# A change to a kernel

A Trainium2 kernel in raw Bass. Each change is traced through the code before it is run; then its result is given, and at the end why.

## The inputs

From the reference program:

~~~python
D_MODEL = 1024
BATCH = 1
SEQ = 512
DEPTH = 2
MEM_LEN = 256
NORM_EPS = 1e-6
RWKV_HEADS = 8
RWKV_HEAD_DIM = 64
RWKV_WIDTH = RWKV_HEADS * RWKV_HEAD_DIM
DECAY_LORA = 64
ICLR_LORA = 64
GATE_LORA = 128
RWKV_IN = 3 * RWKV_WIDTH + 2 * DECAY_LORA + 2 * ICLR_LORA + GATE_LORA
RWKV_SPLITS = [RWKV_WIDTH, 2 * RWKV_WIDTH, 3 * RWKV_WIDTH,
               3 * RWKV_WIDTH + 2 * DECAY_LORA,
               3 * RWKV_WIDTH + 2 * DECAY_LORA + 2 * ICLR_LORA]
SGU_WIDTH = D_MODEL // 2
SGU_GROUPS = 4
SGU_GROUP_DIM = SGU_WIDTH // SGU_GROUPS
SGU_CHUNK = 128
AB_IN = RWKV_IN + 2 * SGU_WIDTH
AB_OUT = RWKV_WIDTH + SGU_WIDTH
DIFF_HEADS = 8
DIFF_HEAD_DIM = 64
DIFF_V_DIM = 2 * DIFF_HEAD_DIM
DIFF_QK_WIDTH = DIFF_HEADS * 2 * DIFF_HEAD_DIM
DIFF_V_WIDTH = DIFF_HEADS * DIFF_V_DIM
DIFF_IN = 2 * DIFF_QK_WIDTH + DIFF_V_WIDTH
Q_BLOCK = 128
CROSS_HEADS = 4
CROSS_HEAD_DIM = D_MODEL // CROSS_HEADS
D_FF = 2816
CONV_WIDTH = 3
N_EVEN = (DEPTH + 1) // 2
N_ODD = DEPTH // 2
~~~

The reference program's inputs, by name, type and shape:

~~~text
x: float32 [1, 512, 1024]
mem: float32 [1, 256, 1024]
mem_norm: float32 [1024]
mix_norm: float32 [2, 1024]
cross_norm: float32 [2, 1024]
ffn_norm: float32 [2, 1024]
ab_w_in: float32 [1, 1024, 2944]
ab_shift_prev: float32 [1, 1920]
ab_shift_next: float32 [1, 1920]
rwkv_w0: float32 [1, 2, 512]
rwkv_w2: float32 [1, 2, 64, 512]
rwkv_a0: float32 [1, 2, 512]
rwkv_a2: float32 [1, 2, 64, 512]
rwkv_g2: float32 [1, 128, 512]
rwkv_k_k: float32 [1, 512]
rwkv_k_a: float32 [1, 512]
rwkv_r_k: float32 [1, 8, 64]
rwkv_out_gain: float32 [1, 8, 64]
sgu_v_gain: float32 [1, 512]
sgu_w_s: float32 [1, 4, 128, 128]
sgu_b: float32 [1, 4, 128]
ab_w_out: float32 [1, 1024, 1024]
diff_w_in: float32 [1, 1024, 3072]
diff_q_gain: float32 [1, 64]
diff_k_gain: float32 [1, 64]
diff_lambda_q1: float32 [1, 64]
diff_lambda_k1: float32 [1, 64]
diff_lambda_q2: float32 [1, 64]
diff_lambda_k2: float32 [1, 64]
diff_out_gain: float32 [1, 128]
diff_w_out: float32 [1, 1024, 1024]
cross_wq: float32 [2, 1024, 1024]
cross_wkv: float32 [2, 1024, 2048]
cross_q_gain: float32 [2, 256]
cross_k_gain: float32 [2, 256]
cross_wo: float32 [2, 1024, 1024]
ffn_w_up: float32 [2, 1024, 5632]
ffn_conv_w: float32 [2, 3, 5632]
ffn_conv_b: float32 [2, 5632]
ffn_w_down: float32 [2, 2816, 1024]
~~~

## The kernel

This version passes the check below. Parts that the changes do not touch are left out, as marked.

~~~python
import math
import concourse.bass as bass
from concourse import mybir
F32 = mybir.dt.float32
F32R = mybir.dt.float32r
ALU = mybir.AluOpType
ACT = mybir.ActivationFunctionType
AX = mybir.AxisListType
P = 128
D = 1024
DC = D // P
SEQ = 512
# ... lines 13 to 20 left out
CH = 64
NCH = SEQ // CH
# ... lines 23 to 46 left out
MASKS = ["LT", "UT", "UTI", "LTI", "T1f", "T1b", "U1f", "U1b"] + [f"X{d}{j}" for d in "fb" for j in range(2, 7)]
RK = {m: (i * CH, CH) for i, m in enumerate(MASKS)}
RK["bones"] = (len(MASKS) * CH, P)
RK["reset"] = (len(MASKS) * CH + P, SEQ)
RK["ident2"] = (len(MASKS) * CH + P + SEQ, HD)
RK_W = len(MASKS) * CH + P + SEQ + HD
# ... lines 53 to 55 left out
    def sig(self, instruction, by=1):
# ... lines 57 to 59 left out
def build(nc, a, out):
    sems = {}
    def S(name):
        if name not in sems:
            sems[name] = nc.alloc_semaphore(name)
        return sems[name]
# ... lines 66 to 78 left out
    X = sb("X", [P, NT, D], 0)
# ... lines 80 to 102 left out
    names5 = ["GBR", "GKA", "GKR", "AI", "UU"]
    U5 = {n: sb(n, [P, 2, 8, CH], r3 + 4096 * i) for i, n in enumerate(names5)}
    GBR, GKA, GKR, AI, UU = (U5[n] for n in names5)
    TT = sb("TT", [P, 2, 8, CH], r3 + 20480)
    XX = sb("XX", [P, 2, 8, CH], r3 + 24576)
# ... lines 108 to 161 left out
    PS = nc.alloc_psum_tensor("PS", [P, 8, BANK], F32)
# ... lines 163 to 168 left out
    plan, use = [], {}
# ... lines 170 to 173 left out
    def gemm(name, w, groups, k0, k1, nb, late=False):
        widths = [nb] * len(groups) if isinstance(nb, int) else nb
        slabs = list(range(k0, k1, 4))
        order = [(gi, k) for gi in range(len(groups)) for k in slabs]
        if late:
            order = [(gi, k) for k in reversed(slabs) for gi in range(len(groups))]
        g_list = [([], n, sum(widths[:gi])) for gi, n in enumerate(widths)]
        for gi, k in order:
# ... lines 182 to 246 left out
    def split_hi(A, upto):
        while A.split < min(upto, len(plan)):
# ... lines 249 to 252 left out
            A.e.activation(part(WHI[i % 3], i), part(WRAW[i % 2], i), ACT.Copy).then_inc(S("w_hi"), 1)
# ... lines 254 to 261 left out
    def gemm_pe(T, name, hi, lo, tokens_out=True, nt=SEQ, operand=None, beside=None):
        e = T.e
        for i, gi, si in sorted((i, gi, si) for gi, g in enumerate(gemms[name]) for si, (i, _, _) in enumerate(g[0])):
# ... lines 265 to 305 left out
    banks_before, before = {}, {0: None, 4: None}
# ... lines 307 to 321 left out
    def norm_act_back(A, tag, nt, gain, hi, b0=0):
        e = A.e
        for k in range(DC):
            e.wait_ge(*at(tag, "tp", k + 1))
            e.activation(hi(k)[:, 0:nt * P], PS[:, b0 + k % 4, 0:nt * P], ACT.Copy,
# ... lines 327 to 343 left out
    def square_tile_act(A, name, tag):
        def evac(gi, b, n):
            if gi == 1:
# ... lines 347 to 349 left out
                A.e.activation(SQ[:, :], X[:, b, :], ACT.Square, accum_out=SM[:, b:b + 1]).then_inc(sem(tag, "sq"), 1)
# ... lines 351 to 358 left out
    def scale_tile_dve(V, tag, t):
        V.e.wait_ge(*at(tag, "rstd", t + 1))
        V.e.tensor_scalar(XN[:, t, :], X[:, t, :], SM[:, 8 + t:9 + t], None, ALU.mult).then_inc(sem(tag, "xn"), 1)
# ... lines 362 to 385 left out
    def add_residual(V, name):
        def evac(gi, b, n):
            o = X[:, b, gi * 512:gi * 512 + 512]
            V.e.tensor_tensor(o, o, PS[:, bank_base(name, gi) + b, :], ALU.add).then_inc(sem(name, "ev"), 1)
        return evac
    def group_sums_dve(V, tok, sq, t, w, ready=None):
# ... lines 392 to 396 left out
        V.mine(e.tensor_reduce(SM[:, 32 + t * n:32 + t * n + n], sq[:, :].rearrange("p (g w) -> p g w", w=w),
                               AX.X, ALU.add))
# ... lines 399 to 420 left out
    def head_sums_act(A, name, dst, sums):
        def evac(gi, b, n):
# ... lines 423 to 427 left out
            A.e.activation(dst(gi, b), PS[:, b, :], ACT.Copy).then_inc(sem(name, "ev"), 1)
# ... lines 429 to 449 left out
    def turn_split_act(A):
        for k in range(DC):
            A.e.wait_ge(*at("dq", "ttp", k + 1))
            for c in range(2):
                r = slice(DHD * c, DHD * c + DHD)
                i = A.e.activation(QF[r, k, c, :], PS[r, 4 + k % 4, :], ACT.Copy,
                                   scale=COLS[r, COL["diff_q_gain"]:COL["diff_q_gain"] + 1])
            i.then_inc(sem("dq", "tev"), 1)
    def turn_act(A, tag, dst, nt, gain, b0=4):
        for k in range(DC):
            A.e.wait_ge(*at(tag, "ttp", k + 1))
            A.e.activation(dst(k), PS[:, b0 + k % 4, 0:nt * P], ACT.Copy, scale=gain(k))\
# ... lines 462 to 466 left out
    def zf_act(A):
        def evac(gi, b, n):
            c = gi * 4 + b
            A.e.activation(ZS[c][:, :], PS[:, b, :], ACT.Copy, scale=SM[:, 200 + c:201 + c]).then_inc(S("zf_main"), 1)
# ... lines 471 to 485 left out
    def zu_beside_act(A):
        def beside(s):
            if s == 0:
# ... lines 489 to 492 left out
                A.e.activation(WST[:, :, :], PS[:, 4, :].rearrange("p (g q) -> p g q", g=4), ACT.Copy).then_inc(S("wst"), 1)
# ... lines 494 to 539 left out
        prep_tanh_act(e, 0, 0, 6)
        prep_tanh_act(e, 0, 1, 4)
        prep_exp_act(e, 0)
    def rw0_dve(V):
        e = V.e
        e.wait_ge(S("w_lo"), fence)
        prep_sum_dve(V, 0)
        e.wait_ge(*at("zu", "done", 4))
        prep_scale_dve(V, 0)
    def zv_act(A):
        def evac(gi, b, n):
            A.e.activation(VG[:, b, :], PS[:, b, :], ACT.Gelu_apprx_tanh).then_inc(sem("zv", "ev"), 1)
            A.e.wait_ge(*at("zv", "ev", b + 1))
            if b > 0:
                A.e.wait_ge(S("sgu_sq"), b)
            A.e.activation(SQ1[:, :], VG[:, b, :], ACT.Square, accum_out=SM[:, b:b + 1]).then_inc(S("sgu_sq"), 1)
        return evac
    def zv_dve(V):
        e = V.e
        def scale(t):
            e.wait_ge(S("sgu_rstd"), t + 1)
            e.tensor_scalar(VG[:, t, :], VG[:, t, :], SM[:, 8 + t:9 + t], None, ALU.mult).then_inc(S("sgu_vg"), 1)
        def evac(gi, b, n):
            e.wait_ge(S("sgu_sq"), b + 1)
            e.tensor_scalar(SM[:, 4 + b:5 + b], SM[:, b:b + 1], 1.0 / 512, EPS, ALU.mult, ALU.add)\
                .then_inc(S("sgu_var"), 1)
            if b > 0:
                scale(b - 1)
            if b == NT - 1:
                scale(b)
        return evac
    def mix0_act(A):
        e = A.e
        for t in range(NT):
            e.wait_ge(S("rw0_vtp"), t + 1)
            e.activation(VTK[:, t, :], PS[:, 4 + t, :], ACT.Copy).then_inc(S("rw0_vtk"), 1)
        for g in range(SGU_G):
            e.wait_ge(S("sgu_b"), g + 1)
            e.activation(HHI[4 + g][:, :], BT[g % 2][:, :], ACT.Copy).then_inc(S("sgu_hi"), 1)
    def sgu_pool(G):
        for t in range(NT):
            G.e.wait_ge(S("sgu_var"), t + 1)
            G.e.tensor_tensor(SM[:, 8 + t:9 + t], SM[:, 4 + t:5 + t], SM[:, 16:17], ALU.pow).then_inc(S("sgu_rstd"), 1)
    def mix0_dve(V):
        e = V.e
        def low_part(g):
            e.wait_ge(S("sgu_hi"), g + 1)
            e.tensor_tensor(HLO[4 + g][:, :], BT[g % 2][:, :], HHI[4 + g][:, :].bitcast(F32), ALU.subtract)\
                .then_inc(S("sgu_lo"), 1)
        for g in range(SGU_G):
            e.wait_ge(S("sgu_mm"), g + 1)
            if g >= 2:
                e.wait_ge(S("sgu_lo"), g - 1)
            b = BT[g % 2]
            V.mine(e.scalar_tensor_tensor(b[:, :].rearrange("p (n q) -> p n q", n=NT),
                                          PS[:, 4 + g, :].rearrange("p (n q) -> p n q", n=NT), col("sgu_v_gain", g),
                                          SGUB[:, g, :].unsqueeze(1).to_broadcast([P, NT, P]), ALU.mult, ALU.add))
            V.wait_mine()
            e.tensor_tensor(b[:, :], b[:, :], UG[:, g, :], ALU.mult).then_inc(S("sgu_b"), 1)
            if g >= 1:
                low_part(g - 1)
        low_part(SGU_G - 1)
    def mix0_pe(T):
        e = T.e
        e.wait_ge(S("wst"), 1)
        e.wait_ge(S("p_lorafree"), 2)
        for t in range(NT):
            for j in range(NJ):
                mm = e.transpose(PS[:, 4 + t, j * P:j * P + P], ZS[ZV + j][:, t * P:t * P + P], ident)
            mm.then_inc(S("rw0_vtp"), 1)
        e.wait_ge(S("sgu_vg"), NT)
        for g in range(SGU_G):
            e.wait_ge(S("rw0_vtk"), g + 1)
            for n in range(NT):
                mm = e.matmul(PS[:, 4 + g, n * P:n * P + P], VG[:, n, g * P:g * P + P], WST[:, g, :], start=True, stop=True)
            mm.then_inc(S("sgu_mm"), 1)
    LV = 5
    STEPS = NCH - 1
    M_LT, M_UT = ("LT", "UT"), ("UT", "LT")
    M_INC = ("UTI", "LTI")
    M_T1, M_U1 = ("T1f", "T1b"), ("U1f", "U1b")
    def xs(x):
        return slice(CH * x, CH * x + CH)
    def chunk(t, x):
        return slice(t * P + x * CH, t * P + x * CH + CH)
    def banks2(b, c0, n):
        return PS[:, b:b + 2, c0:c0 + n]
    def units(tile):
        return tile.rearrange("p (b t) k -> p b t k", b=2)
    def mask8(name):
        return rk(name).unsqueeze(1).to_broadcast([P, 8, CH])
    def mask24(name):
        return rk(name).unsqueeze(1).unsqueeze(1).to_broadcast([P, 2, NT, CH])
    def lora_pe(e, j, which, b0):
        for d in range(2):
            mm = e.matmul(PS[:, b0 + d, :], WL2[half(d), which, j * P:j * P + P], ZS[ZW + which][half(d), :],
                          start=True, stop=True)
        mm.then_inc(S("p_lora"), 1)
    def gram_pe(T, j):
        e = T.e
        ar = AR[j % 2]
        e.wait_ge(S("p_fm"), j + 1)
        if j > 0:
            e.wait_ge(S("p_rfree"), j)
        for d in range(2):
            for t in range(NT):
                for hh in range(2):
                    for x in range(2):
                        mm = e.matmul(PS[xs(x), 4 + hh, (d * NT + t) * CH:(d * NT + t) * CH + CH],
                                      ar[half(hh), d, 0, chunk(t, x)], BET[half(hh), d, chunk(t, x)], start=True, stop=True)
        mm.then_inc(S("p_a"), 1)
        for l, d, b in ((BET, 0, 6), (BET, 1, 0), (KAP, 0, 4), (KAP, 1, 6)):
            if l is KAP:
                e.wait_ge(S("p_afree" if d == 0 else "p_bfree"), 2 * j + (2 if d == 0 else 1))
            elif j > 0:
                e.wait_ge(S("p_yfree" if d == 0 else "p_pfree"), j)
            for t in range(NT):
                for hh in range(2):
                    for x in range(2):
                        mm = e.matmul(PS[xs(x), b + hh, t * P:t * P + P].rearrange("p (s k) -> p s k", s=2),
                                      l[half(hh), d, chunk(t, x)], ar[half(hh), d, 0:2, chunk(t, x)], start=True, stop=True)
            mm.then_inc(S("p_g"), 1)
    def chain_pe(e, j, i):
        if i == 1:
            e.wait_ge(S("p_pt"), j + 1)
            e.wait_ge(S("p_qfree"), j + 1)
            e.wait_ge(S("p_rt"), j + 1)
            e.wait_ge(S("p_yfree"), j + 1)
        else:
            e.wait_ge(S("c_state"), j * (STEPS - 1) + i - 1)
        o = ((i, i - 1), (NCH - 1 - i, NCH - i))
        if i < STEPS:
            for d in range(2):
                for hh in range(2):
                    mm = e.matmul(PS[half(hh), 4, d * HD:d * HD + HD], PT[half(hh), d, o[d][0], :],
                                  QT[half(hh), d, o[d][1], :], start=True, stop=True)
            mm.then_inc(S("c_mm"), 1)
        if i > 1:
            e.wait_ge(S("c_yfree"), j * STEPS + i - 1)
        for d in range(2):
            slot = d if i < NCH // 2 else 1 - d
            for hh in range(2):
                mm = e.matmul(PS[half(hh), 5, slot * CH:slot * CH + CH], QT[half(hh), d, o[d][1], :],
                              RT[half(hh), d, o[d][0] * CH:o[d][0] * CH + CH], start=True, stop=True)
        mm.then_inc(S("c_y"), 1)
    def chain_dve(e, j, i):
        if i < STEPS:
            e.wait_ge(S("c_mm"), j * (STEPS - 1) + i)
            s = QT[:, :, :, :].rearrange("p d c v -> p (d c) v")[:, i:16 - i:15 - 2 * i, :]
            e.tensor_tensor(s, s, PS[:, 4, 0:2 * HD].rearrange("p (d v) -> p d v", d=2), ALU.add).then_inc(S("c_state"), 1)
        e.wait_ge(S("c_y"), j * STEPS + i)
        lo, hi = min(i, NCH - 1 - i), max(i, NCH - 1 - i)
        y = YL[:, j, :].rearrange("p (c t) -> p c t", t=CH)[:, lo:hi + 1:hi - lo, :]
        e.tensor_tensor(y, y, PS[:, 5, 0:2 * CH].rearrange("p (d t) -> p d t", d=2), ALU.add).then_inc(S("c_yfree"), 1)
    def side_pe(T, j, s):
        e = T.e
        if s == 1:
            e.wait_ge(S("p_gfree"), 2 * (j + 1))
            for d in range(2):
                mm = e.matmul(PS[:, 6, :], rk("bones"), TMP[0][:, d, :], start=(d == 0), stop=(d == 1))
            mm.then_inc(S("p_bonmm"), 1)
        elif s == 2:
            if j + 1 < NJ:
                e.wait_ge(S("p_bonfree"), j + 1)
                lora_pe(e, j + 1, 0, 6)
        elif s == 3:
            if j + 1 < NJ:
                e.wait_ge(S("p_lorafree"), 2 * j + 3)
                lora_pe(e, j + 1, 1, 6)
        elif s == 4:
            if j + 1 < NJ:
                e.wait_ge(S("p_lorafree"), 2 * j + 4)
            else:
                e.wait_ge(S("p_bonfree"), j + 1)
            for d in range(2):
                for t in range(NT):
                    for hh in range(2):
                        mm = e.transpose(PS[:, 6 + hh, (d * NT + t) * HD:(d * NT + t) * HD + HD],
                                         AR[j % 2][half(hh), d, 0, t * P:t * P + P], KC[half(hh), HD * hh:HD * hh + HD])
            mm.then_inc(S("p_tok"), 1)
        elif s in (5, 6):
            e.wait_ge(S("p_tokfree"), 3 * j + s - 4)
            for d in range(2):
                for t in range(NT):
                    mm = e.transpose(PS[:, 6 + d, t * P:t * P + P], (BET, KAP)[s - 5][:, d, t * P:t * P + P], ident)
            mm.then_inc(S("p_tok"), 1)
        elif s == 8:
            e.wait_ge(S("p_tokfree"), 3 * j + 3)
            for d in range(2):
                for u in range(8):
                    hh, t = divmod(u, NT)
                    for x in range(2):
                        mm = e.matmul(PS[xs(x), 6 + d, u * CH:u * CH + CH], GKA[xs(x), d, u, :],
                                      VTK[xs(x), t, j * P + HD * hh:j * P + HD * hh + HD], start=True, stop=True)
                mm.then_inc(S("p_x0"), 1)
    def pair_pe(T, j):
        e = T.e
        gram_pe(T, j)
        for lv in range(LV):
            for d in range(2):
                e.wait_ge(S(f"p_u{d}"), j * (LV + 1) + lv + 1)
                if lv == 0 and d == 0:
                    e.wait_ge(S("p_bfree"), 2 * j + 2)
                if lv == 0 and d == 1 and j > 0:
# ... lines 744 to 751 stand in the diff
                chain_pe(e, j - 1, 2 * lv)
            for d in range(2):
                e.wait_ge(S("p_xm"), 2 * (j * LV + lv) + d + 1)
                if lv == 0:
                    e.wait_ge(S("p_tt"), 2 * j + d + 1)
# ... lines 757 to 772 stand in the diff
                    e.wait_ge(S("p_gfree"), 2 * j + 1)
                chain_pe(e, j - 1, 2 * lv + 1)
        for d in range(2):
            e.wait_ge(S(f"p_u{d}"), (j + 1) * (LV + 1))
            e.wait_ge(S("p_ax"), 2 * j + d + 1)
            for u in range(8):
                for x in range(2):
                    mm = e.matmul(PS[xs(x), 2 * d + u // 4, (u % 4) * P:(u % 4) * P + P], UU[xs(x), d, u, :],
                                  AXT[xs(x), d, u, :], start=True, stop=True)
            mm.then_inc(S("p_wu"), 1)
        def tail(b, col0, d, l, r, first, last):
            for t in range(NT):
                for x in range(2):
                    for hh in range(2):
                        mm = e.matmul(PS[half(hh), b + x, col0 + t * CH:col0 + t * CH + CH], l(d, hh, t, x), r(d, hh, t, x),
                                      start=first == "each" or first == "bank" and t == 0,
                                      stop=last == "each" or last == "bank" and t == NT - 1)
            return mm
        v = lambda d, hh, t, x: VTK[xs(x), t, j * P + HD * hh:j * P + HD * hh + HD]
        w = lambda d, hh, t, x: WU[d][xs(x), hh * NT + t, 0:HD]
        uu = lambda d, hh, t, x: WU[d][xs(x), hh * NT + t, HD:P]
        gbr = lambda d, hh, t, x: GBR[xs(x), d, hh * NT + t, :]
        gkr = lambda d, hh, t, x: GKR[xs(x), d, hh * NT + t, :]
        bp = lambda d, hh, t, x: BPD[xs(x), d, t, HD * hh:HD * hh + HD]
        kp = lambda d, hh, t, x: KPD[xs(x), d, t, HD * hh:HD * hh + HD]
        tail(6, 0, 0, v, gkr, "bank", "")
        tail(6, 0, 1, v, gkr, "", "")
        if j > 0:
            e.wait_ge(S("c_yfree"), j * STEPS)
        for d in range(2):
            e.wait_ge(S("p_wuc"), 2 * j + d + 1)
            mm = tail(4, d * 256, d, w, gbr, "each", "each")
        mm.then_inc(S("p_r"), 1)
        tail(6, 0, 0, uu, gbr, "", "")
        tail(6, 0, 1, uu, gbr, "", "bank").then_inc(S("p_y"), 1)
        tail(0, 0, 0, w, bp, "each", "each")
        tail(0, 256, 1, w, bp, "each", "each").then_inc(S("p_p"), 1)
        for d in range(2):
            for t in range(NT):
                for l, r, first in ((bp, uu, True), (kp, v, False)):
                    for x in range(2):
                        for hh in range(2):
                            mm = e.matmul(PS[half(hh), 2 + x, d * 256 + t * CH:d * 256 + t * CH + CH], l(d, hh, t, x),
                                          r(d, hh, t, x), start=first, stop=not first)
        mm.then_inc(S("p_q"), 1)
    def chain_end_pe(T):
        for i in range(1, NCH):
            chain_pe(T.e, NJ - 1, i)
        T.e.wait_ge(S("c_yfree"), NJ * STEPS)
    def prep_tanh_act(e, j, which, b0):
        if which == 0:
            if j > 0:
                e.wait_ge(S("p_bonmm"), j)
        e.wait_ge(S("p_lora"), 2 * j + which + 1)
        if which == 1 and j > 0:
            e.wait_ge(S("p_fm"), j)
        for d in range(2):
            n = d * NJ + j
            i = e.activation(TMP[which][:, d, :], PS[:, b0 + d, :], ACT.Tanh, scale=0.5,
                             bias=SM[:, 216 + 8 * which + n:217 + 8 * which + n])
        i.then_inc(S("p_lorafree"), 1)
    def prep_exp_act(e, j):
        e.wait_ge(S("p_c"), j + 1)
        e.activation(TMP[3][:, :, :], TMP[3][:, :, :], ACT.Exp).then_inc(S("p_e"), 1)
        e.activation(TMP[0][:, :, :], TMP[2][:, :, :], ACT.Exp).then_inc(S("p_e"), 1)
        e.wait_ge(S("p_e"), 3 * j + 2)
        e.activation(TMP[2][:, :, :], TMP[2][:, :, :], ACT.Exp, scale=-1.0).then_inc(S("p_e"), 1)
    def side_act(A, j, s):
        e = A.e
        if s == 1:
            e.wait_ge(S("p_bonmm"), j + 1)
            e.activation(BON[j][:, :], PS[:, 6, :], ACT.Copy).then_inc(S("p_bonfree"), 1)
        elif s in (2, 3):
            if j + 1 < NJ:
                prep_tanh_act(e, j + 1, s - 2, 6)
        elif s == 4:
            e.wait_ge(S("p_tok"), 3 * j + 1)
            for d in range(2):
                i = e.activation(units(AXT[:, d, :, 0:HD]),
                                 banks2(6, d * 256, 256).rearrange("p b (t k) -> p b t k", k=HD), ACT.Copy)
            i.then_inc(S("p_tokfree"), 1)
        elif s in (5, 6):
            e.wait_ge(S("p_tok"), 3 * j + s - 3)
            for d in range(2):
                i = e.activation((BPD, KPD)[s - 5][:, d, :, :], PS[:, 6 + d, :].rearrange("p (t k) -> p t k", k=P), ACT.Copy)
            i.then_inc(S("p_tokfree"), 1)
        elif s == 7:
            if j + 1 < NJ:
                prep_exp_act(e, j + 1)
        elif s == 8:
            for d in range(2):
                e.wait_ge(S("p_x0"), 2 * j + d + 1)
                e.activation(AXT[:, d, :, HD:P], PS[:, 6 + d, :].rearrange("p (u k) -> p u k", k=HD), ACT.Copy)\
                    .then_inc(S("p_ax"), 1)
    def pair_act(A, j):
        e = A.e
        for lv in range(LV):
            side_act(A, j, 2 * lv)
            for d in range(2):
                e.wait_ge(S(f"p_un{d}"), j * LV + lv + 1)
                e.activation(UU[:, d, :, :], PS[:, 2 * d, :].rearrange("p (u k) -> p u k", k=CH), ACT.Copy)\
                    .then_inc(S(f"p_u{d}"), 1)
                if lv < LV - 1:
                    e.wait_ge(S(f"p_tn{d}"), j * (LV - 1) + lv + 1)
                    e.activation(TT[:, d, :, :], PS[:, 2 * d + 1, :].rearrange("p (u k) -> p u k", k=CH), ACT.Copy)\
                        .then_inc(S(f"p_t{d}"), 1)
            side_act(A, j, 2 * lv + 1)
        for d in range(2):
            e.wait_ge(S("p_wu"), 2 * j + d + 1)
            e.activation(WU[d][:, :, :], PS[:, 2 * d:2 * d + 2, :].rearrange("p b (u k) -> p (b u) k", k=P), ACT.Copy)\
                .then_inc(S("p_wuc"), 1)
        e.wait_ge(S("p_y"), j + 1)
        e.activation(YL[:, j, :].rearrange("p (t x i) -> p t x i", t=NT, x=2),
                     banks2(6, 0, 256).rearrange("p x (t i) -> p t x i", i=CH), ACT.Copy).then_inc(S("p_yfree"), 1)
        e.wait_ge(S("p_q"), j + 1)
        if j > 0:
            e.wait_ge(S("c_y"), j * STEPS)
        for d in range(2):
            i = e.activation(QT[:, d, :, :].rearrange("p (t x) v -> p t x v", x=2),
                             banks2(2, d * 256, 256).rearrange("p x (t v) -> p t x v", v=HD), ACT.Copy)
        i.then_inc(S("p_qfree"), 1)
    def ecl(d, j):
        o = (128 if d == 0 else 64) + j * NCH
        return SM[:, o:o + NCH]
    def prep_sum_dve(V, j):
        e = V.e
        e.wait_ge(S("p_lorafree"), 2 * j + 1)
        V.mine(e.tensor_scalar(TMP[0][:, :, :], TMP[0][:, :, :], -0.5 * DECAY, -0.5 * DECAY, ALU.mult, ALU.add))
        e.wait_ge(S("p_lorafree"), 2 * j + 2)
        V.mine(e.tensor_scalar(TMP[1][:, :, :], TMP[1][:, :, :], 0.5, 0.5, ALU.mult, ALU.add))
        V.wait_mine()
        V.mine(e.tensor_tensor_scan(TMP[2][:, 0, :], rk("reset"), TMP[0][:, 0, :], 0.0, ALU.mult, ALU.add))
        V.mine(e.tensor_tensor_scan(TMP[2][:, 1, ::-1], rk("reset"), TMP[0][:, 1, ::-1], 0.0, ALU.mult, ALU.add))
        V.wait_mine()
        e.tensor_tensor(TMP[3][:, :, :], TMP[2][:, :, :], TMP[0][:, :, :], ALU.subtract).then_inc(S("p_c"), 1)
    def both(ap):
        return ap.unsqueeze(1).to_broadcast([P, 2, SEQ])
    def prep_scale_dve(V, j):
        e = V.e
        r, k, kk, ar = both(ZS[ZR + j][:, :]), both(ZS[ZK + j][:, :]), both(KK[:, j, :]), AR[j % 2]
        e.wait_ge(S("p_e"), 3 * j + 1)
        e.scalar_tensor_tensor(ar[:, :, 0, :], kk, -1.0, TMP[3][:, :, :], ALU.mult, ALU.mult)
        e.wait_ge(S("p_e"), 3 * j + 2)
        V.mine(e.tensor_tensor(ar[:, :, 1, :], r, TMP[0][:, :, :], ALU.mult))
        for d, last in ((0, CH - 1), (1, 0)):
            V.mine(e.tensor_copy(ecl(d, j), TMP[0][:, d, last::CH]))
        e.wait_ge(S("p_e"), 3 * j + 3)
        V.wait_mine()
        V.mine(e.tensor_scalar(TMP[3][:, :, :], TMP[1][:, :, :], col("rwkv_k_a", j), SM[:, 232 + j:233 + j], ALU.mult, ALU.add))
        if j > 0:
            e.wait_ge(S("p_tok"), 3 * j)
        V.mine(e.tensor_tensor(BET[:, :, :], kk, TMP[1][:, :, :], ALU.mult))
        V.wait_mine()
        V.mine(e.tensor_tensor(TMP[3][:, :, :], TMP[3][:, :, :], k, ALU.mult))
        V.wait_mine()
        e.scalar_tensor_tensor(TMP[0][:, :, :], TMP[3][:, :, :], col("rwkv_r_k", j), r, ALU.mult, ALU.mult)
        e.tensor_tensor(BET[:, :, :], BET[:, :, :], TMP[2][:, :, :], ALU.mult)
        e.tensor_tensor(KAP[:, :, :], TMP[3][:, :, :], TMP[2][:, :, :], ALU.mult).then_inc(S("p_fm"), 1)
    def part2(b, s):
        return PS[:, b:b + 2, :].rearrange("p b (t s k) -> p b t s k", s=2, k=CH)[:, :, :, s, :]
    def gram_dve(V, j):
        e = V.e
        e.wait_ge(S("p_a"), j + 1)
        for d in range(2):
            e.tensor_tensor(units(AI[:, d, :, :]), banks2(4, d * 256, 256).rearrange("p b (t k) -> p b t k", k=CH),
                            mask24(M_LT[d]), ALU.mult).then_inc(S("p_afree"), 1)
        for d, b in ((0, 6), (1, 0)):
            e.wait_ge(S("p_g"), 4 * j + d + 1)
            V.mine(e.tensor_tensor(units(UU[:, d, :, :]), part2(b, 0), mask24(M_U1[d]), ALU.mult))
            e.tensor_tensor(units(GBR[:, d, :, :]), part2(b, 1), mask24(M_INC[d]), ALU.mult).then_inc(S("p_bfree"), 1)
        e.wait_ge(S("p_afree"), 2 * j + 2)
        for d in range(2):
            V.mine(e.tensor_tensor(AI[:, d, :, :], AI[:, d, :, :], mask8("ident2"), ALU.add))
            V.wait_mine()
            e.tensor_tensor(UU[:, d, :, :], UU[:, d, :, :], mask8("ident2"), ALU.add).then_inc(S(f"p_u{d}"), 1)
        for d in range(2):
            e.tensor_tensor(TT[:, d, :, :], AI[:, d, :, :], mask8(M_T1[d]), ALU.mult).then_inc(S("p_tt"), 1)
    def gram_k_dve(V, j):
        e = V.e
        for d, b in ((0, 4), (1, 6)):
            e.wait_ge(S("p_g"), 4 * j + d + 3)
            e.tensor_tensor(units(GKA[:, d, :, :]), part2(b, 0), mask24(M_UT[d]), ALU.mult)
            e.tensor_tensor(units(GKR[:, d, :, :]), part2(b, 1), mask24(M_INC[d]), ALU.mult).then_inc(S("p_gfree"), 1)
    def tail_dve(V, j):
        e = V.e
        e.wait_ge(S("p_r"), j + 1)
        for d in range(2):
            i = e.tensor_tensor(RT[:, d, :].rearrange("p (t x i) -> p t x i", t=NT, x=2),
                                banks2(4, d * 256, 256).rearrange("p x (t i) -> p t x i", i=CH),
                                AR[j % 2][:, d, 1, :].rearrange("p (t x i) -> p t x i", t=NT, x=2), ALU.add)
        i.then_inc(S("p_rfree"), 1)
        e.wait_ge(S("p_p"), j + 1)
        for d in range(2):
            i = e.tensor_tensor(PT[:, d, :, :].rearrange("p (t x) v -> p t x v", x=2),
                                banks2(0, d * 256, 256).rearrange("p x (t v) -> p t x v", v=HD),
                                rk("ident2").unsqueeze(1).unsqueeze(1).to_broadcast([P, NT, 2, HD]), ALU.add)
        i.then_inc(S("p_pfree"), 1)
    def decay_dve(V, j):
        e = V.e
        e.wait_ge(S("p_rfree"), j + 1)
        e.wait_ge(S("p_pfree"), j + 1)
        for d, (lo, hi, back) in enumerate(((1, NCH, -1), (0, NCH - 1, 1))):
            prev = ecl(d, j)[:, lo + back:hi + back].unsqueeze(2).to_broadcast([P, NCH - 1, HD])
            p = PT[:, d, lo:hi, :]
            i = e.tensor_tensor(p, p, prev, ALU.mult)
            if d == 1:
                i.then_inc(S("p_pt"), 1)
            r = RT[:, d, lo * CH:hi * CH].rearrange("p (c t) -> p c t", t=CH)
            i = e.tensor_tensor(r, r, prev, ALU.mult)
            if d == 1:
                i.then_inc(S("p_rt"), 1)
    def pair_dve(V, j):
        e = V.e
        gram_dve(V, j)
        for lv in range(LV):
            for d in range(2):
                e.wait_ge(S("p_x"), 2 * (j * LV + lv) + d + 1)
                e.tensor_tensor(XX[:, d, :, :], PS[:, 2 * d, :].rearrange("p (u k) -> p u k", k=CH),
                                mask8(f"X{'fb'[d]}{lv + 2}"), ALU.mult).then_inc(S("p_xm"), 1)
            if lv == 0:
                gram_k_dve(V, j)
                if j > 0:
                    decay_dve(V, j - 1)
            for s in (2 * lv, 2 * lv + 1):
                if j > 0 and 1 <= s <= STEPS:
                    chain_dve(e, j - 1, s)
            if lv == 2 and j + 1 < NJ:
                prep_sum_dve(V, j + 1)
            if lv == 3 and j + 1 < NJ:
                prep_scale_dve(V, j + 1)
        tail_dve(V, j)
    def chain_end_dve(V):
        e = V.e
        e.wait_ge(S("p_yfree"), NJ)
        decay_dve(V, NJ - 1)
        for i in range(1, NCH):
            chain_dve(e, NJ - 1, i)
    def fin_pe(T):
        e = T.e
        for j in range(NJ):
            e.wait_ge(S("f_sq"), j + 1)
            e.matmul(PS[:, j, :], rk("bones"), YQ[j][:, :], start=True, stop=True).then_inc(S("f_mm"), 1)
            e.matmul(PS[:, 4 + j, :], WL2[:, 2, j * P:j * P + P], ZS[ZG][:, :], start=True, stop=True)\
                .then_inc(S("f_mm"), 1)
        e.wait_ge(S("f_norm"), NJ)
        e.wait_ge(S("f_gate"), NJ)
    def fin_act(A):
        e = A.e
        for j in range(NJ):
            e.activation(YQ[j][:, :], YL[:, j, :], ACT.Square).then_inc(S("f_sq"), 1)
        for j in range(NJ):
            e.wait_ge(S("f_mm"), 2 * j + 1)
            e.activation(YQ[4 + j][:, :], PS[:, j, :], ACT.Sqrt, scale=1.0 / HD, bias=SM[:, 25:26])\
                .then_inc(S("f_norm"), 1)
            e.wait_ge(S("f_mm"), 2 * j + 2)
            e.activation(YQ[j][:, :], PS[:, 4 + j, :], ACT.Copy).then_inc(S("f_gate"), 1)
        split_hi(A, fence + 2)
        for j in range(NJ):
            e.wait_ge(S("f_out"), j + 1)
            e.activation(HHI[j][:, :], YQ[4 + j][:, :], ACT.Copy).then_inc(S("f_hi"), 1)
    def fin_dve(V):
        e = V.e
        for j in range(NJ):
            V.mine(e.tensor_tensor(BON[j][:, :], BON[j][:, :], ZS[ZV + j][:, :], ALU.mult))
        for j in range(NJ):
            y = YQ[4 + j]
            e.wait_ge(S("f_norm"), j + 1)
            V.mine(e.reciprocal(y[:, :], y[:, :]))
            V.wait_mine()
            V.mine(e.tensor_tensor(y[:, :], y[:, :], YL[:, j, :], ALU.mult))
            V.wait_mine()
            V.mine(e.scalar_tensor_tensor(y[:, :], y[:, :], col("rwkv_out_gain", j), BON[j][:, :], ALU.mult, ALU.add))
            V.wait_mine()
            e.wait_ge(S("f_gate"), j + 1)
            e.tensor_tensor(y[:, :], y[:, :], YQ[j][:, :], ALU.mult).then_inc(S("f_out"), 1)
            if j == 0:
                split_lo(V, fence + 2)
        for j in range(NJ):
            e.wait_ge(S("f_hi"), j + 1)
            e.tensor_tensor(HLO[j][:, :], YQ[4 + j][:, :], HHI[j][:, :].bitcast(F32), ALU.subtract)\
                .then_inc(S("f_lo"), 1)
    SC = 1.0 / math.sqrt(XD)
    def xattn_pe(T, l):
        e, xa = T.e, f"xa{l}"
        for t in range(NT + 2):
            if t < NT:
                if t >= 2:
                    e.wait_ge(*at(xa, "xe", XH * (t - 1)))
                for h in range(XH):
                    for k in range(2):
                        mm = e.matmul(PS[:, 4 * (t % 2) + h // 2, (h % 2) * MEM:(h % 2) * MEM + MEM],
                                      QFT[:, 2 * h + k, t * P:t * P + P], KFT[:, 2 * h + k, :],
                                      start=(k == 0), stop=(k == 1))
                mm.then_inc(sem(xa, "xl"), 1)
            if 1 <= t <= NT:
                xturn_pe(e, xa, t - 1)
            if t >= 2:
                xout_pe(e, xa, t - 2)
    def xturn_pe(e, xa, t):
        e.wait_ge(*at(xa, "xn", t + 1))
        if t >= 1:
            e.wait_ge(*at(xa, "xpc", 2 * t))
# ... lines 1075 to 1091 left out
    def xattn_act(A, l):
        e, xa = A.e, f"xa{l}"
        for t in range(NT + 2):
# ... lines 1095 to 1100 left out
            if 1 <= t <= NT:
                for hp in range(2):
                    e.wait_ge(*at(xa, "xtp", 2 * (t - 1) + hp + 1))
                    e.activation(PTR[:, 2 * hp:2 * hp + 2, :, (t - 1) * P:t * P],
                                 PS[:, 2 + hp, :].rearrange("p (h k q) -> p h k q", h=2, k=2), ACT.Copy)\
                        .then_inc(sem(xa, "xpc"), 1)
            if t >= 2:
                for q in range(2):
                    e.wait_ge(*at(xa, "xpv", 2 * (t - 2) + q + 1))
                    e.activation(HIS[:, 4 * q:4 * q + 4, (t - 2) * P:(t - 1) * P], xout(q), ACT.Copy)\
                        .then_inc(sem(xa, "xohi"), 1)
    def xattn_dve(V, l):
        e, xa = V.e, f"xa{l}"
        for t in range(NT + 2):
            b = 4 * (t % 2)
            if t < NT:
# ... lines 1117 to 1119 left out
                for q in range(2):
                    V.mine(e.tensor_reduce(SM[:, 32 + b + 2 * q:34 + b + 2 * q],
                                           PS[:, b + q, :].rearrange("p (h k) -> p h k", h=2), AX.X, ALU.max))
# ... lines 1123 to 1139 left out
    def up_act(A, l, h):
        name = f"up{l}{h}"
        def evac(gi, b, n):
# ... lines 1143 to 1152 left out
            else:
                A.e.wait_ge(*at(name, "g", 2 * gi + b - 1))
                A.e.activation(GHI[2 * gi + b - 2][:, :], SG[b - 2][:, :], ACT.Copy).then_inc(sem(name, "hi"), 1)
# ... lines 1156 to 1213 left out
    def dattn_act(A):
        e = A.e
        def copy(m):
# ... lines 1217 to 1219 left out
            e.activation(ATT[m % 2][:, :, :], PS[:, 4 + m % 2, :].rearrange("p (k q) -> p k q", k=NT), ACT.Copy)\
                .then_inc(S("datc"), 1)
        def out(m):
            h, t = divmod(m, NT)
            e.wait_ge(S("dpv"), m + 1)
            e.activation(OTK[:, t, h * P:h * P + P], PS[:, 6 + m % 2, 0:P], ACT.Copy, scale=sx(m, 6))\
                .then_inc(S("dov"), 1)
        def bias(h):
# ... lines 1228 to 1230 left out
            e.activation(BIAS[h % 2][:, :], DIST[:, :], ACT.Copy, scale=-slope / DSC).then_inc(S("dbias"), 1)
# ... lines 1232 to 1305 left out
    def dout_act(A):
        e = A.e
        for k in range(DC):
            e.wait_ge(*at("do", "ttp", k + 1))
            e.activation(HHI[k][:, :], PS[:, 4 + k % 4, :], ACT.Copy, scale=SM[:, 27:28]).then_inc(sem("do", "hi"), 1)
# ... lines 1311 to 1316 left out
    def load_x(e):
        for t in range(NT):
            e.dma_start(X[:, t, :], a["x"][0, t * P:t * P + P, :]).then_inc(S(f"x_in{t}"), 16)
    def load_vectors(e):
# ... lines 1321 to 1323 left out
        for i, tile in enumerate(VEC_TILES):
            row = 0
            for name, rows in tile:
# ... lines 1327 to 1331 left out
                else:
                    if name == "ffn_conv_w":
                        v = src.rearrange("l t (r p) -> (l t r) p", p=P)[(i - 2) * 88:(i - 1) * 88, :]
                    elif name in ("rwkv_r_k", "rwkv_out_gain"):
                        v = src.rearrange("e (r h) n -> (e r) (h n)", h=2)
                    elif name in ("rwkv_w0", "rwkv_a0"):
                        v = src.rearrange("e d (r p) -> (e d r) p", p=P)
                    elif name == "mem_norm":
# ... lines 1340 to 1390 left out
    def lambda_dve(V):
# ... lines 1392 to 1396 left out
        for i in range(2):
            e.tensor_reduce(SM[:, 28 + i:29 + i], LAM[:, P * i:P * i + HD], AX.X, ALU.add).then_inc(S("lam_dot"), 1)
# ... lines 1399 to 1432 left out
    def copy_out(A, name, dst):
        def evac(gi, b, n):
            A.e.activation(dst(gi, b), PS[:, b, :], ACT.Copy).then_inc(sem(name, "ev"), 1)
# ... lines 1436 to 1487 left out
    def scalar_program(A):
        def side(name, evac=None, limit=None, beside=None):
            gemm_side(A, name, split_hi, evac, limit, beside)
        norm_act_front(A, "n0", X, SQ, NT, arrives=True)
# ... lines 1492 to 1495 left out
        side("zf", zf_act(A), fence)
        lambda_act(A)
        side("zu", zu_act(A), fence, zu_beside_act(A))
        rw0_act(A)
        side("zv", zv_act(A), fence)
# ... lines 1501 to 1508 left out
        for l in range(2):
            if l == 1:
                norm_act_back(A, "n1", NT, gcol("mix_norm", 1), hhi, 4)
                side("dk", copy_out(A, "dk", to_tok(TOKK)))
                side("dq", copy_out(A, "dq", to_tok(TOKQ)))
                turn_act(A, "dk", lambda k: KF[:, k, :], NT, lambda k: col("diff_k_gain"))
                side("dv", copy_out(A, "dv", to_tok(VV)))
# ... lines 1516 to 1524 left out
            side(("ab", "do")[l], beside=mem_front)
            norm_act_back(A, f"m{l}", MT, gcol("mem_norm"), mhi, 4 * l)
            A.meet()
            norm_act_front(A, f"nx{l}", X, SQ, NT)
            side(f"kk{l}", head_sums_act(A, f"kk{l}", to_tok(KTOK), 64))
            norm_act_back(A, f"nx{l}", NT, gcol("cross_norm", l), hhi, 4)
            side(f"xq{l}", head_sums_act(A, f"xq{l}", to_tok(QTOK), 32))
            turn_act(A, f"xk{l}", lambda k: KFT[:, k, :], MT, lambda k: col("cross_k_gain", 2 * l + k % 2))
            side(f"kv{l}", copy_out(A, f"kv{l}", to_tok(VMEM)))
# ... lines 1534 to 1536 left out
            side(f"xo{l}", square_tile_act(A, f"xo{l}", f"nf{l}"))
            norm_act_back(A, f"nf{l}", NT, gcol("ffn_norm", l), hhi, 4)
            for h in range(2):
                side(f"up{l}{h}", up_act(A, l, h))
                side(f"dn{l}{h}", square_tile_act(A, "dn01", "n1") if (l, h) == (0, 1) else None)
    def vector_program(V):
        def side(name, evac=None, limit=None, beside=None):
            gemm_side(V, name, split_lo, evac, limit, beside)
        norm_dve_front(V, "n0", X, XN, NT)
# ... lines 1546 to 1550 left out
        side("zf", zf_dve(V), fence)
        lambda_dve(V)
        side("zu", None, fence, zu_beside_dve(V))
        rw0_dve(V)
        side("zv", zv_dve(V), fence)
# ... lines 1556 to 1563 left out
        for l in range(2):
            if l == 1:
# ... lines 1566 to 1568 left out
                side("dk")
                side("dq", beside=group_norm_beside(V, "dk", TOKK, "dk"))
                side("dv", beside=group_norm_beside(V, "dq", TOKQ, "dq"))
# ... lines 1572 to 1581 left out
            side(("ab", "do")[l], add_residual(V, ("ab", "do")[l]), beside=mem_front)
            norm_dve_back(V, f"m{l}", MT, gcol("mem_norm"), mhi, mlo, 4 * l)
            V.meet()
            norm_dve_front(V, f"nx{l}", X, XN, NT)
            side(f"kk{l}")
            norm_dve_back(V, f"nx{l}", NT, gcol("cross_norm", l), hhi, hlo, 4)
            head_norm_dve(V, f"xk{l}", f"kk{l}", KTOK, MT, 32)
            side(f"xq{l}")
            head_norm_dve(V, f"xqn{l}", f"xq{l}", QTOK, NT, 0)
            side(f"kv{l}")
            V.meet()
            xattn_dve(V, l)
            side(f"xo{l}", residual_and_norm_dve(V, f"xo{l}", f"nf{l}"))
            norm_dve_back(V, f"nf{l}", NT, gcol("ffn_norm", l), hhi, hlo, 4)
            for h in range(2):
                side(f"up{l}{h}", up_dve(V, l, h))
                side(f"dn{l}{h}", residual_and_norm_dve(V, "dn01", "n1") if (l, h) == (0, 1)
# ... lines 1599 to 1632 left out
    with block:
# ... lines 1634 to 1649 left out
        def _(e):
# ... lines 1651 to 1661 left out
            for g in range(2):
                for t in range(NT):
                    e.wait_ge(*at("dn11", "ev", NT * g + t + 1))
                    e.dma_start(out[0, t * P:t * P + P, g * 512:g * 512 + 512], X[:, t, g * 512:g * 512 + 512])\
                        .then_inc(S("stored"), 16)
            e.wait_ge(S("stored"), 16 * 2 * NT)
def host_constants():
    import numpy as np
    i = np.arange(P)
    p, f = i[:, None] % CH, i[None, :CH]
# ... lines 1672 to 1674 left out
    for lv in range(2, 7):
        level = same(1 << lv) & ~same(1 << (lv - 1))
        c[f"Xf{lv}"] = (level & (p < f)) | (p == f)
        c[f"Xb{lv}"] = (level & (p > f)) | (p == f)
    p, f = i[:, None], i[None, :]
    c["bones"] = same(HD)
    c["reset"] = np.broadcast_to((np.arange(SEQ) % CH != 0)[None, :], (P, SEQ))
# ... lines 1682 to 1704 left out
~~~

## The check

Each version is built for the chip and then run in the instruction-level simulator with its race detector on. The run must end, and the outputs must be finite and agree with the reference within bounds. A version can fail by a data race, a semaphore race, a deadlock, NaN or inf, wrong values, a read of memory that it has not written, or a refusal by the build. The simulator fills memory that was never written with NaN and refuses most reads of bytes that still belong to an earlier tile. The race detector takes semaphore waits and drains, with what follows from them, as order. Queue order serves between TensorE's matmuls and transposes, except in the row-tile case below; on another engine it does not order a compute instruction's write after an earlier compute instruction's read, whatever the distance. It also counts as data races, when nothing orders them, two engines on one PSUM bank and 32-partition quadrant, reads included; two matmuls from different row tiles of one tiling mode into one bank and quadrant; and two Pool instructions in which different Q7 cores both read or both write the same 16 partitions, the cores being counted from each operand's start partition. A wait on an engine's compute instruction covers its earlier compute instructions. Most reads of SBUF or PSUM bytes last written under another tensor's name are refused, padding included.

## Change 1, to the kernel above

~~~diff
--- before.py
+++ after.py
@@ -744,8 +744,8 @@
                     e.wait_ge(S("p_qfree"), j)
                 for u in range(8):
                     for x in range(2):
-                        mm = e.matmul(PS[xs(x), 2 * d, u * CH:u * CH + CH], AI[xs(x), d, u, :], UU[xs(x), d, u, :],
-                                      start=True, stop=True)
+                        mm = e.matmul(PS[xs(x if lv == 0 else 1 - x), 2 * d, u * CH:u * CH + CH], AI[xs(x), d, u, :],
+                                      UU[xs(x), d, u, :], start=True, stop=True)
                 mm.then_inc(S("p_x"), 1)
             side_pe(T, j, 2 * lv)
             if j > 0 and 1 <= 2 * lv <= STEPS:
@@ -757,16 +757,15 @@
                 else:
                     e.wait_ge(S(f"p_t{d}"), j * (LV - 1) + lv)
                 for u in range(8):
-                    for x in range(2):
-                        mm = e.matmul(PS[xs(x), 2 * d, u * CH:u * CH + CH], TT[xs(x), d, u, :], XX[xs(x), d, u, :],
-                                      start=True, stop=True)
-                mm.then_inc(S(f"p_un{d}"), 1)
+                    for y in range(2):
+                        mm_u = e.matmul(PS[xs(y if lv == 0 else 1 - y), 2 * d, u * CH:u * CH + CH], TT[xs(y), d, u, :],
+                                        XX[xs(y), d, u, :], start=True, stop=True)
+                        if lv < LV - 1:
+                            mm_t = e.matmul(PS[xs(1 - y if lv == 0 else y), 2 * d + 1, u * CH:u * CH + CH], XX[xs(y), d, u, :],
+                                            TT[xs(y), d, u, :], start=True, stop=True)
+                mm_u.then_inc(S(f"p_un{d}"), 1)
                 if lv < LV - 1:
-                    for u in range(8):
-                        for x in range(2):
-                            mm = e.matmul(PS[xs(x), 2 * d + 1, u * CH:u * CH + CH], XX[xs(x), d, u, :], TT[xs(x), d, u, :],
-                                          start=True, stop=True)
-                    mm.then_inc(S(f"p_tn{d}"), 1)
+                    mm_t.then_inc(S(f"p_tn{d}"), 1)
             side_pe(T, j, 2 * lv + 1)
             if j > 0 and 2 * lv + 1 <= STEPS:
                 if lv == 0:
~~~

### Trace

1. The diff, hunk by hunk.
- Hunk 1, X product: the output partitions become `xs(x if lv == 0 else 1 - x)` in bank 2d. Operands `AI[xs(x)]`, `UU[xs(x)]` and the `p_x` increment stay.
- Hunk 2, update products: the two loops (U into bank 2d, T into bank 2d+1) are merged. U goes to `xs(y if lv == 0 else 1 - y)`, T to `xs(1 - y if lv == 0 else y)`. `p_un{d}` moves onto `mm_u`, `p_tn{d}` onto `mm_t`.
- No wait is added or removed. No tile, index width or pool is new.

2. Which half holds which chunk? Call the data straight when half x holds chunk x.
- lv 0: `gram_dve` writes AI, UU and TT straight. X takes row half x to `xs(x)`, so XX is straight. U takes half y to `xs(y)`, so UU stays straight. T takes half y to `xs(1 - y)`, so the ACT copy `TT[:, d, :, :]` from bank 2d+1 leaves TT swapped.
- lv 1: AI and UU are straight, and output `xs(1-x)` puts chunk x in half 1-x, so XX is swapped. U multiplies TT half y (chunk 1-y) by XX half y (chunk 1-y) and writes `xs(1-y)`, so chunk 1-y lands in half 1-y and UU is straight. T writes `xs(y)`, so TT stays swapped.
- lv 2 and 3 repeat lv 1. At lv 4 T is skipped and U again returns UU straight.
Every contraction pairs equal chunks.

3. Is the mask on XX right for swapped halves? `mask8(f"X{'fb'[d]}{lv + 2}")` comes from `p, f = i[:, None] % CH, i[None, :CH]` with CH = 64. Both halves carry the same mask if `same` also goes by these p and f; its body is left out, but level 0 already applies one mask to either chunk of a pair, which are like problems. The direction d stays in the free dimension, so chunk exchange does not mix f and b masks.

4. Do later readers expect straight data? `p_wu` uses `UU[xs(x), d, u, :]` with `AXT[xs(x), d, u, :]`; UU is straight after lv 4. TT is read only in the level loop, and the next pair rewrites it whole in `gram_dve` (`mask8(M_T1[d])` from straight AI). XX is rewritten at each level. AI is never rewritten inside the loop. The values therefore agree.

5. Row tiles within one phase. Operands on 64 partitions give row tile 0 or 64; the rule forbids two row tiles unordered into one bank and quadrant.
- X, lv 0: row 0 to partitions 0-63, row 64 to 64-127. lv 1: crossed. Each quadrant sees one row tile.
- Merged U and T, lv 0: row 0 writes bank 2d low and bank 2d+1 high; row 64 writes bank 2d high and bank 2d+1 low. At lv 1 both patterns flip. The banks differ, so the interleaving never puts two row tiles in one bank and quadrant.

6. Row tiles between phases, where pairing changes. TensorE queue order does not serve here, so a wait is needed each time.
- Bank 2d, U at lv 0 (straight) then X at lv 1 (crossed): `e.wait_ge(S(f"p_u{d}"), j * (LV + 1) + lv + 1)` needs 2 at j = 0. gram gives 1, and the second comes from the ACT copy after `p_un{d}` = 1. The increment sits on the last `mm_u`, which covers the earlier ones, both row tiles.
- X at lv 1 then U at lv 1: same pairing, and `p_xm` orders them after the DVE read too.
- Bank 2d+1, T at lv 0 (crossed) then T at lv 1 (straight): `p_t{d}` at `j * (LV - 1) + lv` = 1 comes from the ACT copy of that bank after `p_tn{d}` = 1.
- Bank 2d, lv 4 U (crossed) then `p_wu` (straight): `p_u{d}` reaches `(j + 1) * (LV + 1)` = 6 only after the last UU copy.
- Bank 2d+1, lv 3 T is straight, as `p_wu` is, and `p_t{d}` = 4 was waited at lv 4.

7. First use of banks 1 and 3 in a pair. Gram with BET, d = 1 writes banks 0 and 1, bank 1 from row half 1 into both output halves. T at lv 0, d = 0 now sends row 0 to bank 1's high half. `p_bfree` at 2j+2 was waited before the d = 0 X product, and that increment follows the DVE reads of both banks. Bank 3 with j > 0: the old Q product is copied before `p_qfree`, waited at d = 1. For j = 0 the `zv` tiles come before: `sgu_vg` = NT in `mix0_pe` follows `sgu_var`, `sgu_sq` and the `zv` evacuation. These are closed by waits, not queue order.

8. Does the earlier `p_un{d}` release something still in use? The final order per d is ..., U(7,0), T(7,0), U(7,1), T(7,1). `p_un{d}` fires at U(7,1) while T(7,1) may run. ACT then reads bank 2d and writes UU. T(7,1) reads XX and TT and writes bank 2d+1, so bank and buffers are disjoint. TT is overwritten by ACT only after `p_tn{d}`, on T(7,1), the last reader of TT. XX is overwritten after `p_x` of the next level, on a later TensorE instruction whose completion covers T.

9. Counts. `p_un{d}` gets one increment per level: ACT waits `j * LV + lv + 1`, so 1 to 5, then 6 to 10 for j = 1. `p_tn{d}` gets four per pair, against `j * (LV - 1) + lv + 1`. At lv 4 `mm_t` keeps an old value but the guarded increment does not use it. ACT waits U first, then T, and TensorE issues both without waiting between, so no cycle forms.

10. Legality. Row half and output half already differ in `gram_pe`: `PS[xs(x), 4 + hh, ...]` from `ar[half(hh), ...]`. The Trainium skill, on TensorE, takes the row position from the operands' start partition and the column position from the output's, at 0/32/64/96; 0 and 64 fit. lhsT and rhs share a half in every changed call. Each output is 64 columns, eight to a 512-column bank.

11. Accumulation bits. Every changed product is a one-instruction group with `start=True, stop=True`; a start in the same bank and quadrant clears only bits, not finished data, and none accumulates afterwards.

12. Other TensorE work: `side_pe` and `chain_pe` use banks 4 to 7 during the levels, and their waits are unchanged.

13. Weighing. No fault was found. The riskiest new access is the crossed X product at lv 1 into bank 2d, written just before by the other row tile; `p_u{d}` closes it, and `p_t{d}` closes the like case in bank 2d+1. The forecast is a pass.

Verdict before the run: it passes the check (chance of passing: 94 in 100).

### Result

The version passed the check. It also gave the right result on a Trainium2 chip.

## Why change 1 passed

A near version failed with a data race:

~~~text
PsumBankConflict: PSUM bank conflict (core 0): Activation READ(PS) and the earlier PE WRITE(PS) both use PSUM bank 0, partitions 0-31, and nothing orders them: the earlier instruction is PE instruction #890 and engine Activation is only synchronized with PE instructions through #877.
Prior Instruction I-1190 :  PE Matmult out=[dt.float32@PS_set+448:[[4096, 64], [1, 64]]] in=[dt.float32@TT_95_set+384:[[1024, 64], [1, 64]], dt.float32@XX_96_set+384:[[1024, 64], [1, 64]]] start_tensor_calc=True stop_tensor_calc=True tile_size=(64, 64) tile_position=(0, 0) 
[cut]
~~~

From that version to this one (the hunks that bear on the fault; 3 others are left out):

~~~diff
--- before.py
+++ after.py
@@ -621,33 +621,4 @@
     def xs(x):
         return slice(CH * x, CH * x + CH)
-    SIDES = ((0, 0, 0, 0, 0), (0, 1, 1, 1, 1), (0, 0, 1, 0, 1), (0, 1, 0, 1, 0))
-    def side(lv, u):
-        return SIDES[u % 4][lv]
-    def order_x(lv):
-        return sorted(range(8), key=lambda u: side(lv, u))
-    def order_t(lv):
-        return sorted(range(8), key=lambda u: side(lv, u) ^ side(lv + 1, u))
-    def mixed(order):
-        return [(p, order[p]) for i in range(4) for p in (i, 4 + i)]
-    def place_u(lv, u):
-        return order_x(lv).index(u) if lv >= 0 else u
-    def place_t(lv, u):
-        return order_t(lv).index(u) if lv >= 0 else u
-    def to_x(lv, d, p, h):
-        if lv == 0:
-            return PS[xs(h), 2 * d, p * CH:p * CH + CH]
-        return PS[xs(h), 2 * d + p // 4, p % 4 * CH:p % 4 * CH + CH]
-    def to_t(lv, d, p, h):
-        if lv == 0:
-            return PS[xs(h), 2 * d + 1, p * CH:p * CH + CH]
-        return PS[xs(h), 2 * d + p // 4, 256 + p % 4 * CH:256 + p % 4 * CH + CH]
-    def from_x(lv, d):
-        if lv == 0:
-            return PS[:, 2 * d, :].rearrange("p (b t k) -> p b t k", b=2, k=CH)
-        return banks2(2 * d, 0, 256).rearrange("p b (t k) -> p b t k", k=CH)
-    def from_t(lv, d):
-        if lv == 0:
-            return PS[:, 2 * d + 1, :].rearrange("p (b t k) -> p b t k", b=2, k=CH)
-        return banks2(2 * d, 256, 256).rearrange("p b (t k) -> p b t k", k=CH)
     def chunk(t, x):
         return slice(t * P + x * CH, t * P + x * CH + CH)
@@ -762,11 +733,4 @@
                                       VTK[xs(x), t, j * P + HD * hh:j * P + HD * hh + HD], start=True, stop=True)
                 mm.then_inc(S("p_x0"), 1)
-    def t_product(e, lv, d, places):
-        for i in range(0, len(places), 2):
-            for y in range(2):
-                for p, u in places[i:i + 2]:
-                    mm = e.matmul(to_t(lv, d, p, y ^ side(lv, u) ^ side(lv + 1, u)), XX[xs(y), d, order_x(lv).index(u), :],
-                                  TT[xs(y), d, place_t(lv - 1, u), :], start=True, stop=True)
-        return mm
     def pair_pe(T, j):
         e = T.e
@@ -796,18 +757,14 @@
                 else:
                     e.wait_ge(S(f"p_t{d}"), j * (LV - 1) + lv)
-                for i in range(0, 8, 2):
+                for u in range(8):
                     for y in range(2):
-                        for p, u in mixed(order_x(lv))[i:i + 2]:
-                            mm = e.matmul(to_x(lv, d, p, y ^ side(lv, u)), TT[xs(y), d, place_t(lv - 1, u), :],
-                                          XX[xs(y), d, p, :], start=True, stop=True)
-                mm.then_inc(S(f"p_un{d}"), 1)
-                if lv == 0:
-                    t_product(e, lv, d, [(p, order_t(lv)[p]) for p in range(4)]).then_inc(S(f"p_ts{d}"), 1)
-                elif lv < LV - 1:
-                    t_product(e, lv, d, mixed(order_t(lv))).then_inc(S(f"p_tn{d}"), 1)
-            if lv == 0:
-                for d in range(2):
-                    e.wait_ge(S(f"p_ts{d}"), j + 1)
-                    t_product(e, lv, d, [(p, order_t(lv)[p]) for p in range(4, 8)]).then_inc(S(f"p_tn{d}"), 1)
+                        mm_u = e.matmul(PS[xs(y if lv == 0 else 1 - y), 2 * d, u * CH:u * CH + CH], TT[xs(y), d, u, :],
+                                        XX[xs(y), d, u, :], start=True, stop=True)
+                        if lv < LV - 1:
+                            mm_t = e.matmul(PS[xs(1 - y if lv == 0 else y), 2 * d + 1, u * CH:u * CH + CH], XX[xs(y), d, u, :],
+                                            TT[xs(y), d, u, :], start=True, stop=True)
+                mm_u.then_inc(S(f"p_un{d}"), 1)
+                if lv < LV - 1:
+                    mm_t.then_inc(S(f"p_tn{d}"), 1)
             side_pe(T, j, 2 * lv + 1)
             if j > 0 and 2 * lv + 1 <= STEPS:
@@ -914,9 +870,9 @@
             for d in range(2):
                 e.wait_ge(S(f"p_un{d}"), j * LV + lv + 1)
-                e.activation(units(UU[:, d, :, :]), from_x(lv, d), ACT.Copy)\
+                e.activation(UU[:, d, :, :], PS[:, 2 * d, :].rearrange("p (u k) -> p u k", k=CH), ACT.Copy)\
                     .then_inc(S(f"p_u{d}"), 1)
                 if lv < LV - 1:
                     e.wait_ge(S(f"p_tn{d}"), j * (LV - 1) + lv + 1)
-                    e.activation(units(TT[:, d, :, :]), from_t(lv, d), ACT.Copy)\
+                    e.activation(TT[:, d, :, :], PS[:, 2 * d + 1, :].rearrange("p (u k) -> p u k", k=CH), ACT.Copy)\
                         .then_inc(S(f"p_t{d}"), 1)
             side_act(A, j, 2 * lv + 1)
~~~

The easiest place to break is the moment `mm_u.then_inc(S(f"p_un{d}"), 1)` fires: the last `mm_t` is queued after that U product and may still be writing PSUM while ACT starts its copy. What keeps it safe is the bank choice. U goes to `PS[..., 2 * d, ...]`, T to `PS[..., 2 * d + 1, ...]`, and ACT reads only `PS[:, 2 * d, :]` after `p_un`; bank 2d+1 is read after `p_tn`, which sits on the last T.

The near version packed both products into the same two banks after level 0: `to_t` wrote columns 256 to 511 of bank `2 * d + p // 4`, while `from_x` read columns 0 to 255 of both. Its `p_un` also preceded the T product. The message's write at PS+448 with TT+384 and XX+384 fits only that T product: level 1, d = 0, p = 3, u = 5, since 256 + 3·64 = 448. ACT, ordered only through #877, read bank 0 against #890.

The rule is bank and quadrant, not address: the check, the message and the Trainium skill's PSUM page agree. The level-to-level change of row tile is closed by `p_u{d}` and `p_t{d}`. The near version's result on a chip: not run.

The trace in hindsight. The forecast was right. Step 8 decided it: it set the last T against ACT's copy after `p_un{d}` and found bank 2d against bank 2d+1, the separation that the near version lacked. Step 5 closes the row-tile risk within a phase by placement, and steps 6 and 7 close it between phases, by waits where the pairing changes; the recounts hold (`p_u` 1 + 5 = 6 per pair, `p_t` 4 at level 4, `p_un` 1 to 5 then 6 to 10). Step 3 rested on the left-out body of `same`; the pass settles that the masks suit swapped halves in the simulator, and the separate chip run gave the right result too. Step 13 named the crossed X at level 1 as riskiest, closed by `p_u{d}`; the near run's failure was at step 8's place.

To carry over. When two matmul streams are interleaved or repacked and one stream's semaphore releases a reader while the other still runs, check that the reader's PSUM banks and quadrants exclude every bank the running stream writes; disjoint columns do not suffice.
